# Conditioned transformer block with attention, convolution, pooling and gated feed-forward

A Trainium2 kernel in raw Bass, and a series of changes to it. Each change is traced through the code, then its result is given.

Five instruction streams run in one block and are ordered only by semaphores. The sync engine loads weight units into the three `raw` slots, the pool engine splits each unit into a high and a low part, and the tensor engine multiplies the parts into `psA` and `psB`. The scalar and vector engines empty those results and split activations the same way into `ahi` and `alo`. Attention, convolution and pooling branches run in turn, each gated through `sg` and added into `merged`, and a feed-forward loop of 11 steps and a final normalisation follow. SBUF is a single arena in which successive lists of tensors reuse the same bytes, so a semaphore wait must also stand between the last use of one tensor and the first write of the next.

## The inputs

The reference program's inputs, by name, type and shape:

~~~text
x_prompt: float32 [1, 1024, 1024]
x_sample: float32 [8, 8, 1024]
cache_k: float32 [1, 80, 128, 8, 64]
cache_v: float32 [1, 80, 128, 8, 64]
cache_logf: float32 [1, 80, 128, 8]
state_conv: float32 [1, 8, 2, 512]
state_pool: float32 [1, 8, 15, 512]
page_table: int32 [8, 8]
c_prompt: float32 [1, 1024]
c_sample: float32 [8, 1024]
ada_w: float32 [1, 1024, 6144]
ada_b: float32 [1, 6144]
w_in: float32 [1, 1024, 6664]
b_forget: float32 [1, 8]
conv_w: float32 [1, 3, 512]
pool_w: float32 [1, 4, 128, 128]
pool_scale: float32 [1, 512]
w_br_attn: float32 [1, 512, 1024]
w_br_conv: float32 [1, 512, 1024]
w_br_pool: float32 [1, 512, 1024]
w_o: float32 [1, 1024, 1024]
ln1_g: float32 [1, 1024]
ln1_b: float32 [1, 1024]
w_gate_up: float32 [1, 1024, 5632]
w_down: float32 [1, 2816, 1024]
ln2_g: float32 [1, 1024]
ln2_b: float32 [1, 1024]
~~~

## The kernel

This version passes the check below. Parts that the changes do not touch are left out, as marked.

~~~python
from contextlib import ExitStack
import numpy as np
import concourse.bass as bass
from concourse import mybir
F32 = mybir.dt.float32
F32R = mybir.dt.float32r
I32 = mybir.dt.int32
ALU = mybir.AluOpType
ACT = mybir.ActivationFunctionType
P = 128
D = 1024
KD = D // P
NP = 1024
QT = NP // P
DB, DS = 8, 8
NS = DB * DS
T = 1092
TU = NP + NS
CH = T // 3
SC = NP - 2 * CH
H, HD = 8, 64
HP = H // 2
PAST, PAGE = 1024, 128
NPG = PAST // PAGE
LK = PAST + DS
HALF = 512
NT = HALF // P
POOL_WIN = (2, 4, 8, 16)
PST = 15
LEAD = 16
FF = 2816
FFIT = FF // (2 * P)
OFF_Q, OFF_K, OFF_V, OFF_F = 0, HALF, 2 * HALF, 3 * HALF
OFF_CB = OFF_F + H
OFF_CC, OFF_CH, OFF_P, OFF_G = (OFF_CB + i * HALF for i in (1, 2, 3, 4))
ALPHA = 2 ** 0.25
EPS = 1e-5
NEG = -1.0e30
NCOND = 1 + DB
SH1, SC1, G1, SH2, SC2, G2 = (KD * i for i in range(6))
ADAC = 6 * D // 512
# ... lines 42 to 44 left out
RING = 3
NTILE = 2 * QT
GROUPS = [(r * QT + i, list(range(j, min(j + 4, i + 1))))
          for r in range(2) for i in range(QT) for j in range(0, i + 1, 4)]
NG = len(GROUPS)
LAST_GROUP = [max(g for g, (n, _) in enumerate(GROUPS) if n == t) for t in range(NTILE)]
class Links:
    def __init__(self, eng, sem):
        self.eng, self.sem, self.n, self.off = eng, sem, 0, 0
    def __call__(self, ins):
        ins.then_inc(self.sem, 1)
        self.n += 1
        self.eng.wait_ge(self.sem, self.off + self.n)
    def enter(self, turn, per):
        self.base, self.per, self.off, self.n = self.n, per, turn * per + self.n, 0
    def leave(self, turns):
        assert self.n == self.per, f"{self.n} links in the loop's body, not {self.per}"
        self.off, self.n = 0, self.base + turns * self.per
def build(nc, a, out):
    with ExitStack() as ctx:
        def sem(name):
            return ctx.enter_context(nc.semaphore(name))
        size = (nc.sbuf_bytes_remaining - 64) // 128 * 128
        ctx.enter_context(nc.sbuf_tensor("arena", [P, size // 4], F32))
        base = (nc.sbuf_base - size + 31) // 32 * 32
        class Region:
            def __init__(self, off, size):
                self.off, self.end = off, off + size
            def __call__(self, name, shape, dt=F32):
                o = self.off
                self.off += (4 * int(np.prod(shape[1:])) + 31) // 32 * 32
                assert self.off <= self.end, (name, self.off - self.end)
                return nc.alloc_sbuf_tensor_at(name, shape, dt, offset=o)
        HSZ, MSZ = 4 * 2 * KD * T, 4 * KD * T
# ... lines 79 to 110 left out
        R = Region(r_h, HSZ)
# ... lines 112 to 120 left out
        R = Region(r_a, MSZ)
        ada = [R("ada0", [P, KD, 512]), R("ada1", [P, KD, 512])]
        S = Region(r_s, r_end - r_s)
# ... lines 124 to 128 left out
        R = Region(r_m, MSZ)
# ... lines 130 to 133 left out
        R = Region(r_m, MSZ)
# ... lines 135 to 138 left out
        S = Region(r_s, r_end - r_s)
# ... lines 140 to 144 left out
        R = Region(r_m, MSZ)
        kpage = R("kpage", [P, NPG, HALF])
        kt_s = R("kt_s", [P, HP, LK])
        S = Region(r_s, r_end - r_s)
# ... lines 149 to 153 left out
        S = Region(r_s, r_end - r_s)
        sg = [S("sg0", [P, T]), S("sg1", [P, T])]
        part = [S("part0", [P, T]), S("part1", [P, T])]
        S = Region(r_s, r_end - r_s)
# ... lines 158 to 163 left out
        S = Region(r_s, r_end - r_s)
# ... lines 165 to 169 left out
        S = Region(r_s, r_end - r_s)
# ... lines 171 to 174 left out
        S = Region(r_s, r_end - r_s)
# ... lines 176 to 178 left out
        R = Region(r_h, HSZ)
# ... lines 180 to 183 left out
        def pst_(name, shape):
            return ctx.enter_context(nc.psum_tensor(name, shape, F32))
        psA, psB = pst_("psA", [P, 3, 512]), pst_("psB", [P, 3, 512])
        mi = [pst_("ps6", [P, 512]), pst_("ps7", [P, 512])]
        GP = [psA, psB]
        def cols(ps, n=P):
            return ps[0:n, :, 0:CH]
        def c3(x):
            return x.rearrange("p (c n) -> p c n", c=3)
        def flat(ps):
            return ps[:, :, :].rearrange("p a b -> p (a b)")
        def scratch(name, shape):
            return nc.dram_tensor(name, shape, F32).ap()
        x_keep = scratch("x_keep", [P, KD, T])
        nd_p = scratch("nd_p", [H, NP])
        nd_s = scratch("nd_s", [NS, LK])
        w_in, w_gu, w_dn, w_o = a["w_in"][0], a["w_gate_up"][0], a["w_down"][0], a["w_o"][0]
        names = """c_in vec_in x_in st_in lfp_in bf_in pt_in ada0_in ada1_in ada2_in copied
            consts eye idle c_silu       lfp_tr lfp_copied
            x_tr x_dve x_act x_stored xt_done xt_mod ada_used modrow_done mod_tr mod_done hhi_done hlo_done
            raw0 raw1 raw2 w_split w_used dve_link act_link pool_link
            gemm_done z_done setup_tr setup_copied e_done lf_done lf_tr  lfs_out lfnew_in scan_done nd_out lfo_out
            q_done k_done v_done qhi_done ql_done kv_done kl_done vf_done tok_tr tok_copied
            kst vst vl_done decay_in
            s_done mx_done p_done pn_done tr_done pth_done ptl_done o_done ah_done al_done
            kpg_in vpg_in dec_in vnew_in kt_tr kt_act kt_dve  qbd_done ss_done sm_done se_done sp_done
            pt_tr pt_act pt_dve ov_done om_done fold_done sah_done sal_done pad_done sconst qbd_zero
            cb_done cc_done ch_done cc_copied u_done y_done chi_done clo_done ul_done ul_tr ul_copied ul_out
             pcopied pf_done phi_done plo_done pt2_tr pt2_copied pt2_out  mhi_done mlo_done
               wo_ev xr0_in xr1_in mean_done d_done sq_done var_done ve_done sd_done
            xn_done x1_done h2_done   xa_done
            fg_done fu_done sil_done ft_done fhi_done flo_done dn_done dn_ev dn_part
            gb_in yt_done yv_done ysd_done yn_done yg_done y0_out y1_out y2_out""".split()
        s = {n: sem(n) for n in names}
        for n in ("gA", "gB", "bA", "bB", "sgA", "sgB", "mA", "mB"):
            s[n] = sem(n)
        raw_in = [s["raw0"], s["raw1"], s["raw2"]]
        ada_in = [s["ada0_in"], s["ada1_in"], s["ada2_in"]]
        def x_group(g):
            if g < 2 * KD:
                return xt[:, g // 2, 512 * (g % 2):512 * (g % 2) + 512]
            return xt[:, 4 * (g - 2 * KD):4 * (g - 2 * KD) + 4, NP:TU]
        def x_bank(g):
            ps = psB[:, g % 3, 0:512 if g < 2 * KD else 4 * NS]
            return ps if g < 2 * KD else ps.rearrange("p (a b) -> p a b", b=NS)
        def modrow_copy(act, j):
            act.wait_ge(s["ada_used"], j + 1)
            if j >= 2:
                act.wait_ge(s["mod_tr"], j - 1)
            nc.scalar.copy(modrow[:, j % 2, :], psA[0:NCOND, j % 2, :]).then_inc(s["modrow_done"], 1)
        def h2_high(act, k):
            act.wait_ge(s["h2_done"], k + 1)
            nc.scalar.copy(hhi[:, k, :], tmp[k % 2][:, :]).then_inc(s["hhi_done"], 1)
        def apart(eng):
            eng.sem_inc(s["idle"], 1)
        block = ctx.enter_context(nc.Block())
        @block.sync
        def _(sp):
            def wunit(u, slot, src, shape=None):
                if not isinstance(u, int) or u >= RING:
                    sp.wait_ge(s["w_split"], u - RING + 1)
                    if not isinstance(u, int):
                        apart(sp)
                dst = raw[slot][:, :, :]
                if shape:
                    dst = dst.rearrange("p (k j) n -> p k (j n)", k=shape)
                sp.dma_start(dst, src).then_inc(raw_in[slot], 16)
            def tiles(w, c, n=P):
                return w.rearrange("(k p) n -> p k n", p=P)[:, :, bass.ds(c, n)]
            sp.dma_start(c9[0:1, :], a["c_prompt"]).then_inc(s["c_in"], 16)
            sp.dma_start(c9[1:NCOND, :], a["c_sample"]).then_inc(s["c_in"], 16)
            sp.dma_start(ptab[:, :], a["page_table"].rearrange("b (o n) -> o (b n)", o=1)).then_inc(s["pt_in"], 16)
            sp.dma_start(stok[:, :], a["state_pool"].rearrange("o b t c -> (o b t) c")).then_inc(s["st_in"], 16)
            sp.dma_start(ctok[:, :], a["state_conv"].rearrange("o b t c -> (o b t) c")).then_inc(s["st_in"], 16)
            sp.dma_start(bfor[:, :], a["b_forget"].rearrange("o h -> h o")).then_inc(s["bf_in"], 16)
            xv = a["x_prompt"][0].rearrange("(n p) d -> p n d", p=P)
            for j in range(2):
                sp.dma_start(xtok[:, 4 * j:4 * j + 4, :], xv[:, 4 * j:4 * j + 4, :]).then_inc(s["x_in"], 16)
# ... lines 262 to 269 left out
            def ada_chunk(j):
                if j >= 3:
                    sp.wait_ge(s["ada_used"], j - 2)
                sp.dma_start(ada[j % 3][:, :, :], adav[:, :, 512 * j:512 * j + 512]).then_inc(ada_in[j % 3], 16)
# ... lines 274 to 298 left out
            sp.wait_ge(s["vl_done"], HP)
            sp.wait_ge(s["vst"], 32 * HP)
            sp.wait_ge(s["kst"], 32 * HP)
            sp.wait_ge(s["o_done"], NTILE * HP)
            def sample_loads(b):
# ... lines 304 to 318 left out
            def branch_loads(u0, gate, w):
                with sp.Fori(0, 4) as i:
                    for j in range(2):
                        wunit(i * 3 + (u0 + j), (u0 + j) % RING, tiles(w_in, i * 256 + (OFF_G + gate * D + j * P)))
                    wunit(i * 3 + (u0 + 2), (u0 + 2) % RING, tiles(w, i * 256, 256), 4)
# ... lines 324 to 336 left out
            def ff_cols(u0, slot, i, f):
                for j in range(2):
                    wunit(u0 + j, (slot + j) % RING, tiles(w_gu, i * 256 + (j * FF + f * P)))
            def dn_rows(u0, slot, i):
                rows = w_dn.rearrange("(i k p) n -> i p k n", k=2, p=P)
                for j in range(2):
                    src = rows[bass.ds(i, 1), :, :, j * 512:j * 512 + 512].rearrange("o p k n -> p (o k) n")
                    wunit(u0 + j, (slot + j) % RING, src, 2)
# ... lines 345 to 351 left out
            dn_rows(U_FFE, U_FFE, FFIT - 1)
            sp.wait_ge(s["fg_done"], 2 * FFIT)
            sp.wait_ge(s["fu_done"], 2 * FFIT)
            sp.dma_start(gb[:, 0, :], a["ln2_g"].to_broadcast([P, D])).then_inc(s["gb_in"], 16)
            sp.dma_start(gb[:, 1, :], a["ln2_b"].to_broadcast([P, D])).then_inc(s["gb_in"], 16)
# ... lines 357 to 367 left out
            sp.wait_ge(s["lfs_out"], 16)
            sp.wait_ge(s["kst"], 32 * HP)
            sp.wait_ge(s["vst"], 32 * HP)
            sp.wait_ge(s["ul_out"], 32 * NT)
            sp.wait_ge(s["pt2_out"], 32 * NT)
        @block.gpsimd
        def _(pool):
            link = Links(pool, s["pool_link"])
            link(nc.gpsimd.memset(ident[:, :], 0.0))
            link(nc.gpsimd.affine_select(out=ident[:, :], in_=ident[:, :], compare_op=ALU.not_equal, fill=1.0,
                                         base=0, pattern=[[-1, P]], channel_multiplier=1))
            nc.gpsimd.tensor_copy(identr[:, :], ident[:, :]).then_inc(s["eye"], 1)
            link(nc.gpsimd.memset(fill[:, :], 0.0))
            link(nc.gpsimd.affine_select(out=fill[:, :], in_=fill[:, :], compare_op=ALU.is_ge, fill=NEG,
                                         base=0, pattern=[[-1, P]], channel_multiplier=1))
            nc.gpsimd.tensor_copy(maskr[:, :], fill[:, :]).then_inc(s["eye"], 1)
            nc.gpsimd.memset(zeros[:, :], 0.0).then_inc(s["consts"], 1)
            nc.gpsimd.memset(ones[:, :], 1.0).then_inc(s["consts"], 1)
            def band(x, fill_, lo):
                return nc.gpsimd.affine_select(
                    out=x, in_=x, compare_op=ALU.is_ge, fill=fill_, base=0 if lo else DS - 1,
                    pattern=[[-DS if lo else DS, H]] + ([[0, DS]] if len(x.shape) == 3 else []),
                    channel_multiplier=1 if lo else -1)
# ... lines 391 to 401 left out
            for t in range(LEAD):
                nc.gpsimd.memset(recip[:, t:t + 1], 1.0 / (t + 1)).then_inc(s["consts"], 1)
            def parts(slot, n=8):
                apart(pool)
                link(nc.gpsimd.tensor_copy(whi[slot][:, 0:n, :], raw[slot][:, 0:n, :]))
                nc.gpsimd.tensor_tensor(wlo[slot][:, 0:n, :], raw[slot][:, 0:n, :],
                                        whi[slot][:, 0:n, :].bitcast(F32), ALU.subtract).then_inc(s["w_split"], 1)
            def one(u, n=8):
                pool.wait_ge(raw_in[u % RING], 16 * (u // RING + 1))
                if u >= RING:
                    pool.wait_ge(s["w_used"], u - RING + 1)
                parts(u % RING, n)
            def three(first, turns, extra=None, per=3):
                with pool.Fori(0, turns) as i:
                    link.enter(i, per)
                    for j in range(3):
                        u = first + j
                        pool.wait_ge(raw_in[u % RING], i * 16 + 16 * (u // RING + 1))
                        pool.wait_ge(s["w_used"], i * 3 + (u - RING + 1))
                        parts(u % RING)
                    if extra:
                        extra(i)
                link.leave(turns)
            def values(p):
                pool.wait_ge(s["tok_copied"], p * 2 + 2)
                if not isinstance(p, int):
                    pool.wait_ge(s["o_done"], p * NTILE)
                apart(pool)
                link(nc.gpsimd.tensor_copy(vhi[:, :, :], tok[:, 0:QT, :]))
                nc.gpsimd.tensor_tensor(vlo[:, :, :], tok[:, 0:QT, :], vhi[:, :, :].bitcast(F32),
                                        ALU.subtract).then_inc(s["vl_done"], 1)
            for u_ in range(4):
                one(u_)
            values(0)
            with pool.Fori(1, HP) as p:
                link.enter(p - 1, 4)
                for j in range(3):
                    u_ = U_QKV + j
                    pool.wait_ge(raw_in[u_ % RING], p * 16 + 16 * (u_ // RING + 1))
                    pool.wait_ge(s["w_used"], p * 3 + (u_ - RING + 1))
                    parts(u_ % RING)
                values(p)
            link.leave(HP - 1)
            pool.wait_ge(s["al_done"], NTILE * HP)
            pool.wait_ge(s["kst"], 32 * HP)
            pool.wait_ge(s["vst"], 32 * HP)
            nc.gpsimd.memset(qbd[:, :], 0.0).then_inc(s["qbd_zero"], 1)
            three(U_BRA, 36 // 3)
            for u_ in range(U_POOL, U_POOL + 4):
                one(u_)
            one(U_POOL + 4, NT)
            three(U_BRP, 4)
            for u_ in range(U_WO, U_FF):
                one(u_)
            three(U_FF, 2 * (FFIT - 1))
            for u_ in range(U_FFE, U_END):
                one(u_)
            pool.wait_ge(s["gb_in"], 32)
            for t in range(QT + 1):
                n = P if t < QT else NS
                pool.wait_ge(s["yn_done"], t + 1)
                y = yo[t % 3][0:n, :]
                nc.gpsimd.tensor_tensor(y, y, gb[0:n, 0, :], ALU.mult).then_inc(s["yg_done"], 1)
                pool.wait_ge(s["yg_done"], 2 * t + 1)
                nc.gpsimd.tensor_tensor(y, y, gb[0:n, 1, :], ALU.add).then_inc(s["yg_done"], 1)
        @block.scalar
        def _(act):
            link = Links(act, s["act_link"])
            act.wait_ge(s["c_in"], 32)
            nc.scalar.activation(c9s[:, :], c9[:, :], ACT.Silu).then_inc(s["c_silu"], 1)
            for g in range(1, 18, 2):
                act.wait_ge(s["x_tr"], g + 1)
                nc.scalar.copy(x_group(g), x_bank(g)).then_inc(s["x_act"], 1)
            for j in range(4):
                modrow_copy(act, j)
            act.wait_ge(s["lfp_tr"], 2)
            nc.scalar.copy(lfall[:, 0:PAST], flat(psB)[0:NS, 0:PAST]).then_inc(s["lfp_copied"], 1)
            for k in range(KD):
                act.wait_ge(s["xt_mod"], k + 1)
# ... lines 481 to 510 left out
            for first, last in ((0, 1), (1, HP)):
                with act.Fori(first, last) as p:
# ... lines 513 to 524 left out
                    if first:
                        act.wait_ge(s["vst"], p * 32)
                        act.wait_ge(s["vl_done"], p)
                    token_major(p, psB, 0, "k_prompt", "k_sample", "kst")
                    act.wait_ge(s["v_done"], p + 1)
                    act.wait_ge(s["kl_done"], p + 1)
                    nc.scalar.copy(c3(kv[:, :]), cols(psA)).then_inc(s["vf_done"], 1)
                    act.wait_ge(s["kst"], p * 32 + 32)
                    token_major(p, psA, 1, "v_prompt", "v_sample", "vst")
                    def exp(n):
                        w = (n % QT + 1) * P
                        act.wait_ge(s["mx_done"], p * NTILE + (n + 1))
                        nc.scalar.activation(prob[n % 2][:, 0:w], prob[n % 2][:, 0:w], ACT.Exp, bias=negmax[:, n % 2:n % 2 + 1],
                                             accum_out=rowsum[:, n % 2:n % 2 + 1]).then_inc(s["p_done"], 1)
# ... lines 539 to 550 left out
                    def a_hi(n):
                        r, i = n // QT, n % QT
                        act.wait_ge(s["o_done"], p * NTILE + (n + 1))
                        rows = slice(HD * r, HD * r + HD)
                        nc.scalar.copy(ahi[rows, bass.ds(p, 1), i * P:(i + 1) * P], GP[n % 2][rows, 2:3, 0:P]).then_inc(s["ah_done"], 1)
# ... lines 556 to 572 left out
                act.wait_ge(s["sm_done"], b + 1)
                nc.scalar.activation(decs[:, :], decs[:, :], ACT.Exp, bias=negmax[0:NS, 0:1],
                                     accum_out=rowsum[0:NS, 0:1]).then_inc(s["se_done"], 1)
                act.wait_ge(s["pt_tr"], b * 2 + 1)
                nc.scalar.copy(ptrs[:, 0:NPG, :].rearrange("p a b -> p (a b)"), psB[:, 0, :]).then_inc(s["pt_act"], 1)
                act.wait_ge(s["fold_done"], b + 1)
                nc.scalar.copy(ahi[:, :, bass.ds(b * DS + NP, DS)],
                               psB[:, 1, 128:128 + HP * DS].rearrange("p (a b) -> p a b", a=HP)).then_inc(s["sah_done"], 1)
            def gates(j):
                with act.Fori(0, 4) as i:
                    for x, ps in (("A", psA), ("B", psB)):
                        act.wait_ge(s[f"g{x}"], i + (4 * j + 1))
                        k = "AB".index(x)
                        nc.scalar.activation(c3(sg[k][:, :]), cols(ps), ACT.Sigmoid).then_inc(s[f"sg{x}"], 1)
            gates(0)
            act.wait_ge(s["mA"], 4)
            act.wait_ge(s["mB"], 4)
            with act.Fori(0, NT) as i:
                act.wait_ge(s["cc_done"], i + 1)
                nc.scalar.copy(c3(cc[:, :]), cols(psA)).then_inc(s["cc_copied"], 1)
                act.wait_ge(s["ul_tr"], i + 1)
                nc.scalar.copy(utok[:, :], mi[0][0:18, 0:P]).then_inc(s["ul_copied"], 1)
                act.wait_ge(s["ul_copied"], i + 1)
                act.dma_start(out["conv_prompt"][0, 0][:, bass.ds(i * P, P)], utok[0:2, :]).then_inc(s["ul_out"], 16)
                act.dma_start(out["conv_sample"][0].rearrange("b t c -> (b t) c")[:, bass.ds(i * P, P)], utok[2:18, :]).then_inc(s["ul_out"], 16)
                act.wait_ge(s["y_done"], i + 1)
                nc.scalar.copy(ahi[:, bass.ds(i, 1), :], yc[:, None, :]).then_inc(s["chi_done"], 1)
                act.wait_ge(s["ul_out"], i * 32 + 32)
            act.wait_ge(s["clo_done"], NT)
            gates(1)
            act.wait_ge(s["mA"], 8)
            act.wait_ge(s["mB"], 8)
            for g in range(NT):
                act.wait_ge(s["gemm_done"], 1 + g + 1)
                if g:
                    act.wait_ge(s["pf_done"], g)
                    act.wait_ge(s["pt2_tr"], g)
                nc.scalar.copy(c3(pb[:, LEAD:LEAD + T]), cols(GP[g % 2])).then_inc(s["pcopied"], 1)
                act.wait_ge(s["pt2_tr"], g + 1)
                if g:
                    act.wait_ge(s["pt2_out"], 32 * g)
                link(nc.scalar.copy(ptok[0:PST, 0, :], mi[0][0:PST, 0:P]))
                nc.scalar.copy(ptok[:, 1, :], mi[0][0:NS, P:2 * P]).then_inc(s["pt2_copied"], 1)
                act.wait_ge(s["pt2_copied"], g + 1)
                act.dma_start(out["pool_prompt"][0, 0][:, g * P:(g + 1) * P], ptok[0:PST, 0, :]).then_inc(s["pt2_out"], 16)
                act.dma_start(out["pool_sample"][0, :, PST - DS:PST, g * P:(g + 1) * P], ptok[:, 1, :]).then_inc(s["pt2_out"], 16)
                act.wait_ge(s["pf_done"], g + 1)
                nc.scalar.copy(ahi[:, g, :], yp[:, :]).then_inc(s["phi_done"], 1)
            for g in range(NT):
                act.wait_ge(s["gemm_done"], 5 + g + 1)
                nc.scalar.activation(c3(ahi[:, g, :]), cols(GP[g % 2]), ACT.Copy,
                                     scale=vecs[:, V_PS + g:V_PS + g + 1]).then_inc(s["mhi_done"], 1)
            act.wait_ge(s["plo_done"], NT)
            gates(2)
            act.wait_ge(s["gA"], 12)
            act.wait_ge(s["gB"], 12)
            for k in range(KD):
                act.wait_ge(s["mB" if k % 2 else "mA"], 8 + k // 2 + 1)
                nc.scalar.copy(hhi[:, k, :], merged[:, k, :]).then_inc(s["hhi_done"], 1)
            act.wait_ge(s["mB"], 12)
            act.wait_ge(s["mA"], 12)
            for k in range(KD):
                if k >= 2:
                    act.wait_ge(s["wo_ev"], k - 1)
                act.dma_start(xr[k % 2][:, :], x_keep[:, k, :]).then_inc(s[f"xr{k % 2}_in"], 16)
            for k in range(KD):
                act.wait_ge(s["d_done"], k + 1)
                if k >= 2:
# ... lines 641 to 651 left out
            def silu(i, k):
                n = 2 * i + (k + 1)
                act.wait_ge(s["fg_done"], n)
                if not isinstance(i, int) or i:
                    act.wait_ge(s["ft_done"], n - 2)
                nc.scalar.activation(c3(sil[k][:, :]), cols(psA), ACT.Silu).then_inc(s["sil_done"], 1)
            def f_high(i, k):
                n = 2 * i + (k + 1)
                act.wait_ge(s["ft_done"], n)
                if not isinstance(i, int) or i:
                    act.wait_ge(s["dn_done"], KD * i)
                nc.scalar.copy(ahi[:, k, :], ft[k][:, :]).then_inc(s["fhi_done"], 1)
            silu(0, 0)
            f_high(0, 0)
# ... lines 666 to 677 left out
        def _(dve):
            link = Links(dve, s["dve_link"])
            V = nc.vector
            def per_batch(m):
                return m[:, :, 1:NCOND, None].to_broadcast([P, m.shape[1], DB, DS])
            def modulate(k, x, y, shift, scale):
                link(V.tensor_tensor(y[:, NP:TU].rearrange("p (b t) -> p b t", b=DB),
                                     x[:, NP:TU].rearrange("p (b t) -> p b t", b=DB),
                                     mod[:, scale + k, 1:NCOND, None].to_broadcast([P, DB, DS]), ALU.mult))
                link(V.tensor_tensor(y[:, NP:TU].rearrange("p (b t) -> p b t", b=DB),
                                     y[:, NP:TU].rearrange("p (b t) -> p b t", b=DB),
                                     mod[:, shift + k, 1:NCOND, None].to_broadcast([P, DB, DS]), ALU.add))
                return V.tensor_scalar(y[:, 0:NP], x[:, 0:NP], mod[:, scale + k, 0:1], mod[:, shift + k, 0:1],
                                       ALU.mult, ALU.add)
# ... lines 692 to 706 left out
            def mod_chunk(j):
                dve.wait_ge(s["mod_tr"], j + 1)
                V.tensor_tensor(mod[:, 4 * j:4 * j + 4, :], mi[j % 2][:, 0:4 * NCOND].rearrange("p (a b) -> p a b", a=4),
                                vecs[:, V_ADA + 4 * j:V_ADA + 4 * j + 4, None].to_broadcast([P, 4, NCOND]),
                                ALU.add).then_inc(s["mod_done"], 1)
# ... lines 712 to 717 left out
            dve.wait_ge(s["x_dve"], 9)
            dve.wait_ge(s["eye"], 2)
            dve.wait_ge(s["lfp_copied"], 1)
            for k in range(KD):
                modulate(k, xt[:, k, :], xt[:, k, :], SH1, SC1).then_inc(s["xt_mod"], 1)
# ... lines 723 to 739 left out
            dve.wait_ge(s["lf_done"], 1)
            dve.wait_ge(s["consts"], 2)
            V.tensor_tensor_scan(z8[:, 0:NP], ones[0:H, 0:1].to_broadcast([H, NP]), nl8[:, 0:NP], 0.0,
                                 ALU.mult, ALU.subtract).then_inc(s["scan_done"], 1)
            dve.wait_ge(s["lfnew_in"], 16 * DB)
            dve.wait_ge(s["lfp_copied"], 1)
            V.tensor_tensor_scan(dsamp[:, :], ones[0:NS, 0:1].to_broadcast([NS, LK]), lfall[:, :], 0.0,
                                 ALU.mult, ALU.subtract).then_inc(s["scan_done"], 1)
# ... lines 748 to 774 left out
                    def normalise(n):
                        w = (n % QT + 1) * P
                        dve.wait_ge(s["p_done"], p * NTILE + (n + 1))
                        link(V.reciprocal(rowinv[:, n % 2:n % 2 + 1], rowsum[:, n % 2:n % 2 + 1]))
                        V.tensor_scalar(prob[n % 2][:, 0:w], prob[n % 2][:, 0:w], rowinv[:, n % 2:n % 2 + 1], None,
                                        ALU.mult).then_inc(s["pn_done"], 1)
                    def pt_low(n):
                        for g, (t, blocks) in enumerate(GROUPS):
                            if t == n:
                                w = len(blocks) * P
                                dve.wait_ge(s["pth_done"], p * NG + (g + 1))
                                hi = pthi[g % 3][:, 0:len(blocks), :].bitcast(F32).rearrange("p a b -> p (a b)")
                                V.tensor_tensor(ptlo[g % 3][:, 0:len(blocks), :].rearrange("p a b -> p (a b)"),
                                                mi[g % 2][:, 0:w], hi, ALU.subtract).then_inc(s["ptl_done"], 1)
                    def a_low(n):
                        r, i = n // QT, n % QT
                        rows = slice(HD * r, HD * r + HD)
                        dve.wait_ge(s["ah_done"], p * NTILE + (n + 1))
                        V.tensor_tensor(alo[rows, bass.ds(p, 1), i * P:(i + 1) * P], GP[n % 2][rows, 2:3, 0:P],
                                        ahi[rows, bass.ds(p, 1), i * P:(i + 1) * P].bitcast(F32),
                                        ALU.subtract).then_inc(s["al_done"], 1)
# ... lines 796 to 809 left out
            dve.wait_ge(s["qbd_zero"], 1)
            dve.wait_ge(s["kst"], 32 * HP)
            dve.wait_ge(s["vst"], 32 * HP)
            with dve.Fori(0, DB) as b:
                link.enter(b, 3)
# ... lines 815 to 860 left out
            branch(0)
            dve.wait_ge(s["mA"], 4)
            dve.wait_ge(s["mB"], 4)
            link(V.memset(u[:, 0:2], 0.0))
            link(V.memset(yc[:, TU:T], 0.0))
            with dve.Fori(0, NT) as i:
                link.enter(i, 9)
                def tap(k):
                    return vecs[:, bass.ds(i + (V_CW + 4 * k), 1)]
# ... lines 870 to 882 left out
                                                op0=ALU.mult, op1=ALU.add))
                    link(V.scalar_tensor_tensor(out=ysmp, in0=us[:, :, k:k + DS], scalar=tap(k), in1=ysmp,
                                                op0=ALU.mult, op1=ALU.add))
                dve.wait_ge(s["cb_done"], i + 1)
                V.tensor_tensor(c3(yc[:, :]), cols(psA), c3(yc[:, :]), ALU.mult).then_inc(s["y_done"], 1)
                dve.wait_ge(s["chi_done"], i + 1)
                V.tensor_tensor(alo[:, bass.ds(i, 1), :], yc[:, None, :], ahi[:, bass.ds(i, 1), :].bitcast(F32),
                                ALU.subtract).then_inc(s["clo_done"], 1)
                dve.wait_ge(s["clo_done"], i + 1)
                dve.wait_ge(s["ul_tr"], i + 1)
            link.leave(NT)
            branch(1)
            dve.wait_ge(s["mA"], 8)
            dve.wait_ge(s["mB"], 8)
            link(V.memset(ps0[:, :, 0:1], 0.0))
            link(V.memset(pb[:, 0:LEAD], 0.0))
            link(V.memset(yp[:, TU:T], 0.0))
            dve.wait_ge(s["consts"], 2 + LEAD)
            for g, win in enumerate(POOL_WIN):
                link(V.tensor_copy(ps0[:, :, 1:1 + PST], pst[:, g, :].rearrange("p (b t) -> p b t", b=DB)))
                dve.wait_ge(s["pcopied"], g + 1)
                new = pb[:, LEAD + NP:LEAD + TU].rearrange("p (b t) -> p b t", b=DB)
                link(V.tensor_copy(ps0[:, :, LEAD:], new))
                x, xs = pb, ps0
                for k, (y, ys) in enumerate(((w1, ps1), (w2, ps2), (w1, ps1), (w2, ps2))[:g + 1]):
                    d = 2 ** k
                    lo = 2 * d - 1
                    link(V.tensor_tensor(y[:, lo:LEAD + NP], x[:, lo:LEAD + NP], x[:, lo - d:LEAD + NP - d], ALU.add))
                    link(V.tensor_tensor(ys[:, :, lo:], xs[:, :, lo:], xs[:, :, lo - d:LEAD + DS - d], ALU.add))
                    x, xs = y, ys
                if g:
                    dve.wait_ge(s["phi_done"], g)
                link(V.scalar_tensor_tensor(out=yp[:, 0:NP], in0=x[:, LEAD:LEAD + NP], scalar=1.0 / win,
                                            in1=pb[:, LEAD:LEAD + NP], op0=ALU.mult, op1=ALU.subtract))
                link(V.tensor_tensor(x[:, LEAD:LEAD + win - 1], x[:, LEAD:LEAD + win - 1], recip[:, 0:win - 1], ALU.mult))
# ... lines 918 to 921 left out
                dve.wait_ge(s["phi_done"], g + 1)
                V.tensor_tensor(alo[:, g, :], yp[:, :], ahi[:, g, :].bitcast(F32), ALU.subtract).then_inc(s["plo_done"], 1)
                dve.wait_ge(s["plo_done"], g + 1)
            for g in range(NT):
                dve.wait_ge(s["mhi_done"], g + 1)
                V.scalar_tensor_tensor(out=c3(alo[:, g, :]), in0=cols(GP[g % 2]), scalar=vecs[:, V_PS + g:V_PS + g + 1],
                                       in1=c3(ahi[:, g, :].bitcast(F32)), op0=ALU.mult, op1=ALU.subtract).then_inc(s["mlo_done"], 1)
            branch(2)
            dve.wait_ge(s["mA"], 12)
            dve.wait_ge(s["mB"], 12)
            for k in range(KD):
                dve.wait_ge(s["hhi_done"], KD + k + 1)
# ... lines 934 to 971 left out
            def product(i, k):
                n = 2 * i + (k + 1)
                dve.wait_ge(s["fu_done"], n)
                dve.wait_ge(s["sil_done"], n)
                if not isinstance(i, int) or i:
                    dve.wait_ge(s["flo_done"], n - 2)
                V.tensor_tensor(c3(ft[k][:, :]), cols(psB), c3(sil[k][:, :]), ALU.mult).then_inc(s["ft_done"], 1)
            def f_low(i, k):
                dve.wait_ge(s["fhi_done"], 2 * i + (k + 1))
                V.tensor_tensor(alo[:, k, :], ft[k][:, :], ahi[:, k, :].bitcast(F32), ALU.subtract).then_inc(s["flo_done"], 1)
            def down(i):
                for t in range(KD):
                    ps = GP[t % 2]
                    dve.wait_ge(s["dn_done"], i * KD + (t + 1))
                    acc = merged[:, t, :]
                    g2 = mod[:, G2 + t, 0:1]
                    V.scalar_tensor_tensor(out=acc[:, 0:2 * CH].rearrange("p (c n) -> p c n", c=2), in0=ps[:, 0:2, 0:CH], scalar=g2,
                                           in1=acc[:, 0:2 * CH].rearrange("p (c n) -> p c n", c=2),
                                           op0=ALU.mult, op1=ALU.add).then_inc(s["dn_part"], 1)
                    V.scalar_tensor_tensor(out=acc[:, 2 * CH:NP], in0=ps[:, 2, 0:SC], scalar=g2, in1=acc[:, 2 * CH:NP],
                                           op0=ALU.mult, op1=ALU.add).then_inc(s["dn_part"], 1)
                    V.tensor_tensor(t64[:, t % 2, :].rearrange("p (b t) -> p b t", b=DB),
                                    ps[:, 2, SC:SC + NS].rearrange("p (b t) -> p b t", b=DB),
                                    mod[:, G2 + t, 1:NCOND, None].to_broadcast([P, DB, DS]), ALU.mult).then_inc(s["dn_ev"], 1)
                    dve.wait_ge(s["dn_ev"], i * KD + (t + 1))
                    V.tensor_tensor(acc[:, NP:TU], acc[:, NP:TU], t64[:, t % 2, :], ALU.add).then_inc(s["dn_part"], 1)
            product(0, 0)
            f_low(0, 0)
            product(0, 1)
            f_low(0, 1)
            with dve.Fori(1, FFIT) as i:
# ... lines 1003 to 1006 left out
                f_low(i, 1)
                dve.wait_ge(s["dn_part"], i * (3 * KD))
            down(FFIT - 1)
            dve.wait_ge(s["dn_part"], 3 * KD * FFIT)
            def finish(t):
                n = P if t < QT else NS
# ... lines 1013 to 1030 left out
        def _(pe):
# ... lines 1032 to 1047 left out
            def unit(u):
                pe.wait_ge(s["w_split"], u + 1)
            def used():
                pe.drain().then_inc(s["w_used"], 1)
            pe.wait_ge(s["eye"], 2)
            pe.wait_ge(s["c_silu"], 1)
            for k in range(KD):
                m = tr(mi[0][:, k * NCOND:(k + 1) * NCOND], c9s[:, k * P:(k + 1) * P], ident[0:NCOND, 0:NCOND])
# ... lines 1056 to 1077 left out
            def ada_mm(j):
                pe.wait_ge(ada_in[j % 3], 16 * (j // 3 + 1))
                if j >= 2:
                    pe.wait_ge(s["modrow_done"], j - 1)
                for k in range(KD):
                    m = mm(psA[0:NCOND, j % 2, :], ct[:, k, :], ada[j % 3][:, k, :], start=k == 0, stop=k == KD - 1)
                m.then_inc(s["ada_used"], 1)
            def ada_tr(j):
                pe.wait_ge(s["modrow_done"], j + 1)
                if j >= 2:
                    pe.wait_ge(s["mod_done"], j - 1)
                for k in range(4):
                    m = tr(mi[j % 2][:, k * NCOND:(k + 1) * NCOND], modrow[:, j % 2, k * P:(k + 1) * P], ident[0:NCOND, 0:NCOND])
                m.then_inc(s["mod_tr"], 1)
            def ada_run(j0, j1):
                for j in range(j0, j1 + 1):
                    if j < j1:
                        ada_mm(j)
                    if j > j0:
                        ada_tr(j - 1)
# ... lines 1098 to 1101 left out
            for j in range(2):
                for g in range(4 * j, 4 * j + 4):
                    m = tr(psB[0:NS, j, (g % 4) * P:(g % 4 + 1) * P], lfpast[:, g, :, :].rearrange("p b h -> p (b h)"), ident[:, :])
                m.then_inc(s["lfp_tr"], 1)
            ada_run(4, ADAC)
            pe.wait_ge(s["hlo_done"], KD)
# ... lines 1108 to 1116 left out
            pe.wait_ge(s["z_done"], 1)
            pe.wait_ge(s["lfp_copied"], 1)
            for first, last in ((0, 1), (1, HP)):
                with pe.Fori(first, last) as p:
# ... lines 1121 to 1131 left out
                    def token_major(ps, which):
                        for n in range(QT):
                            m = tr(ps[:, n // 4, (n % 4) * P:(n % 4 + 1) * P], kv[:, n * P:(n + 1) * P], ident[:, :])
                        m.then_inc(s["tok_tr"], 1)
                        tr(ps[0:NS, 2, 0:P], kv[:, NP:TU], ident[:, :]).then_inc(s["tok_tr"], 1)
# ... lines 1137 to 1169 left out
                    def values(n):
                        o = GP[n % 2][:, 2, 0:P]
                        if n >= 2:
                            pe.wait_ge(s["al_done"], p * NTILE + (n - 1))
                        if n == 0:
                            pe.wait_ge(s["vl_done"], p + 1)
                        for g, (t, blocks) in enumerate(GROUPS):
                            if t != n:
                                continue
                            pe.wait_ge(s["ptl_done"], p * NG + (g + 1))
                            for j, kb in enumerate(blocks):
                                mm(o, vhi[:, kb, :], pthi[g % 3][:, j, :], start=kb == 0, stop=False)
                                mm(o, vhi[:, kb, :], ptlo[g % 3][:, j, :], start=False, stop=False)
                                m = mm(o, vlo[:, kb, :], pthi[g % 3][:, j, :], start=False, stop=kb == n % QT)
                        m.then_inc(s["o_done"], 1)
# ... lines 1185 to 1227 left out
            def branch(j, u0, free_a, free_b, ready):
                with pe.Fori(0, 4) as i:
# ... lines 1230 to 1240 left out
                    used()
                    pe.wait_ge(s["mA"], i + (4 * j + 1))
                    pe.wait_ge(s["mB"], i + (4 * j + 1))
            branch(0, U_BRA, (s["ss_done"], DB), (s["sal_done"], DB), ((s["sal_done"], DB), (s["pad_done"], 2)))
            with pe.Fori(0, NT) as i:
# ... lines 1246 to 1258 left out
            for g in range(NT):
# ... lines 1260 to 1268 left out
                tr(mi[0][0:PST, 0:P], pb[:, LEAD + NP - PST:LEAD + NP], ident[:, :])
                tr(mi[0][0:NS, P:2 * P], pb[:, LEAD + NP:LEAD + TU], ident[:, :]).then_inc(s["pt2_tr"], 1)
            unit(U_POOL + NT)
            for g in range(NT):
                if g >= 2:
                    pe.wait_ge(s["mlo_done"], g - 1)
                pe.wait_ge(s["plo_done"], g + 1)
                gemm(0, (U_POOL + NT) % RING, GP[g % 2], [(g, g)], ahi, alo, done=s["gemm_done"])
            used()
# ... lines 1278 to 1295 left out
            def hidden(i, k, u0, slot):
                n = 2 * i + (k + 1)
                unit(u0)
                gemm(0, slot % RING, psA, all_k, done=s["fg_done"])
                used()
                unit(u0 + 1)
                gemm(0, (slot + 1) % RING, psB, all_k, done=s["fu_done"])
                used()
            def downs(i, u0, slot):
                for h in range(2):
                    unit(u0 + h)
                    for t in range(4 * h, 4 * h + 4):
                        if t < 2:
                            pe.wait_ge(s["sil_done" if t == 0 else "ft_done"], 2 * i + 3 if not (isinstance(i, int) and i == FFIT - 1) else 2 * FFIT)
                        else:
                            pe.wait_ge(s["dn_ev"], i * KD + (t - 1))
                        if t == 0:
                            pe.wait_ge(s["flo_done"], 2 * i + 2)
                        gemm(0, (slot + h) % RING, GP[t % 2], [(k * 4 + t % 4, k) for k in range(2)], ahi, alo, done=s["dn_done"])
                    used()
            pe.wait_ge(s["hlo_done"], 3 * KD)
            hidden(0, 0, U_FF0, U_FF0)
            pe.wait_ge(s["sil_done"], 1)
            pe.wait_ge(s["ft_done"], 1)
            hidden(0, 1, U_FF0 + 2, U_FF0 + 2)
            with pe.Fori(1, FFIT) as i:
                u0 = i * 6 + (U_FF - 6)
                pe.wait_ge(s["sil_done"], 2 * i)
                pe.wait_ge(s["ft_done"], 2 * i)
                hidden(i, 0, u0, U_FF)
                downs(i - 1, u0 + 2, U_FF + 2)
                pe.wait_ge(s["dn_ev"], i * KD)
                hidden(i, 1, u0 + 4, U_FF + 4)
            downs(FFIT - 1, U_FFE, U_FFE)
            pe.wait_ge(s["dn_part"], 3 * KD * FFIT)
            for t in range(QT + 1):
                n = P if t < QT else NS
# ... lines 1333 to 1337 left out
_INS = ["x_prompt", "x_sample", "cache_k", "cache_v", "cache_logf", "state_conv", "state_pool", "page_table", "c_prompt",
        "c_sample", "ada_w", "ada_b", "w_in", "b_forget", "conv_w", "pool_w", "pool_scale", "w_br_attn", "w_br_conv",
        "w_br_pool", "w_o", "ln1_g", "ln1_b", "w_gate_up", "w_down", "ln2_g", "ln2_b"]
_OUTS = {
# ... lines 1342 to 1347 left out
def kernel(**inputs):
# ... lines 1349 to 1352 left out
    for name in _INS:
        x = np.ascontiguousarray(inputs[name])
        arrays[f"in_{name}"] = x
        a[name] = nc.dram_tensor(f"in_{name}", x.shape, mybir.dt.from_np(x.dtype), kind="ExternalInput").ap()
    out = {n: nc.dram_tensor(f"out_{n}", sh, F32, kind="ExternalOutput").ap() for n, sh in _OUTS.items()}
# ... lines 1358 to 1361 left out
~~~

## The check

Each version is built for the chip and then run in the instruction-level simulator with its race detector on. The run must end, and the outputs must be finite and agree with the reference within bounds. A version can fail by a data race (a PSUM bank conflict among them), a semaphore race, a deadlock, NaN or inf, wrong values, a read of memory that it has not written, or a refusal by the build. The simulator fills memory that was never written with NaN and refuses most reads of bytes that still belong to an earlier tile.

## Change 1, to the kernel above

~~~diff
--- before.py
+++ after.py
@@ -235,7 +235,7 @@
             act.wait_ge(s["h2_done"], k + 1)
             nc.scalar.copy(hhi[:, k, :], tmp[k % 2][:, :]).then_inc(s["hhi_done"], 1)
         def apart(eng):
-            eng.sem_inc(s["idle"], 1)
+            eng.wait_ge(s["eye"], 2)
         block = ctx.enter_context(nc.Block())
         @block.sync
         def _(sp):
@@ -895,7 +895,6 @@
             dve.wait_ge(s["mA"], 8)
             dve.wait_ge(s["mB"], 8)
             link(V.memset(ps0[:, :, 0:1], 0.0))
-            link(V.memset(pb[:, 0:LEAD], 0.0))
             link(V.memset(yp[:, TU:T], 0.0))
             dve.wait_ge(s["consts"], 2 + LEAD)
             for g, win in enumerate(POOL_WIN):
~~~

The change makes `apart` wait for `eye` to reach 2 instead of incrementing `idle`, and deletes the vector engine's memset of `pb[:, 0:LEAD]`. Two things are to be checked: whether `eye` reaches 2 without needing progress from an engine that waits in `apart`, and whether `pb[:, 0:LEAD]` holds zeros whenever the window sums into `w1` read it.

Both increments of `eye` sit on the pool engine's own copies into `identr` and `maskr`. They stand before the first `parts`, and the instructions ahead of them wait only through `link`, on the pool's own `pool_link`. So `eye` reaches 2 without progress from `sp` or from any later pool instruction, and `apart` holds nobody for good.

`LEAD` is 16 and `T` is 1092. Act's copy fills `pb[:, LEAD:LEAD + T]`, columns 16 to 1107, while columns 0 to 15 belonged to the deleted memset. On the first turn `g` and `k` are 0, `x` is `pb`, and `d` and `lo` are 1. The first sum into `w1` therefore reads `pb` columns 1 to 1039 and 0 to 1038.

The arena's lists restart at the same offset, as in `S = Region(r_s, r_end - r_s)`, which also places `sg0`. Columns 0 to 15 thus hold nothing of `pb`, only an earlier tensor's bytes or memory never written, and the check fails the read either way. A chip would be harmed too: column 16 of `w1`, the first prompt position, adds column 15 of `pb`.

Verdict: it reads memory that it has not written, or goes out of bounds.

Result: the version read memory that it had not written, or went out of bounds.

~~~text
RuntimeError: Attempt to read data for sbuf tensor pb_138 (id: 96) accessed memory that's potentially conflicting with
  - sg0_128 (line 77, 
~~~

## Change 2, to the kernel above

~~~diff
--- before.py
+++ after.py
@@ -199,7 +199,7 @@
         nd_s = scratch("nd_s", [NS, LK])
         w_in, w_gu, w_dn, w_o = a["w_in"][0], a["w_gate_up"][0], a["w_down"][0], a["w_o"][0]
         names = """c_in vec_in x_in st_in lfp_in bf_in pt_in ada0_in ada1_in ada2_in copied
-            consts eye idle c_silu       lfp_tr lfp_copied
+            consts eye c_silu       lfp_tr lfp_copied
             x_tr x_dve x_act x_stored xt_done xt_mod ada_used modrow_done mod_tr mod_done hhi_done hlo_done
             raw0 raw1 raw2 w_split w_used dve_link act_link pool_link
             gemm_done z_done setup_tr setup_copied e_done lf_done lf_tr  lfs_out lfnew_in scan_done nd_out lfo_out
@@ -235,15 +235,13 @@
             act.wait_ge(s["h2_done"], k + 1)
             nc.scalar.copy(hhi[:, k, :], tmp[k % 2][:, :]).then_inc(s["hhi_done"], 1)
         def apart(eng):
-            eng.sem_inc(s["idle"], 1)
+            eng.wait_ge(s["eye"], 2)
         block = ctx.enter_context(nc.Block())
         @block.sync
         def _(sp):
             def wunit(u, slot, src, shape=None):
                 if not isinstance(u, int) or u >= RING:
                     sp.wait_ge(s["w_split"], u - RING + 1)
-                    if not isinstance(u, int):
-                        apart(sp)
                 dst = raw[slot][:, :, :]
                 if shape:
                     dst = dst.rearrange("p (k j) n -> p k (j n)", k=shape)
@@ -622,7 +620,6 @@
                 act.wait_ge(s["gemm_done"], 5 + g + 1)
                 nc.scalar.activation(c3(ahi[:, g, :]), cols(GP[g % 2]), ACT.Copy,
                                      scale=vecs[:, V_PS + g:V_PS + g + 1]).then_inc(s["mhi_done"], 1)
-            act.wait_ge(s["plo_done"], NT)
             gates(2)
             act.wait_ge(s["gA"], 12)
             act.wait_ge(s["gB"], 12)
~~~

The change drops the `idle` semaphore, makes `apart` wait on `eye`, removes its call from `wunit`, and deletes act's wait on `plo_done` before `gates(2)`. Two things are to be checked: whether `gates(2)` writes `sg` only after the subtractions counted by `plo_done` have read `yp`, and whether each looped load in `wunit` overwrites a `raw` slot only after `w_split` covers its last use.

The subtraction into `alo[:, g, :]` reads `yp` and raises `plo_done`, four times, once for each entry of `POOL_WIN`; `NT` is also 4. The tensor engine runs `pe.wait_ge(s["plo_done"], g + 1)` before each of four multiplies that signal `gemm_done`. Act waits for `gemm_done` at `5 + g + 1`, counts 6 to 9, after an earlier loop that used 2 to 5. Count 9 comes from the fourth multiply, which started with `plo_done` at 4. The Trainium skill's PSUM page calls the ScalarE queue strict FIFO, so the sigmoids of `gates(2)` come behind that wait and behind all four reads of `yp`.

`wunit` keeps `sp.wait_ge(s["w_split"], u - RING + 1)`. With `RING` at 3, unit u reuses the slot of unit u-3, and a count of u-2 covers units 0 to u-3. Each unit raises `w_split` once, on the `wlo` subtraction, and `link` has already closed the `whi` copy, so both reads of `raw` precede the load. The removed call added only an increment after that wait. In `parts`, `apart` now waits on two increments from the head of the pool's own stream.

Verdict: it passes the check.

Result: the version passed the check.

## Change 3, on top of change 2

This one passes the check and is taken as given; later changes start from it.

~~~diff
--- before.py
+++ after.py
@@ -620,6 +620,7 @@
                 act.wait_ge(s["gemm_done"], 5 + g + 1)
                 nc.scalar.activation(c3(ahi[:, g, :]), cols(GP[g % 2]), ACT.Copy,
                                      scale=vecs[:, V_PS + g:V_PS + g + 1]).then_inc(s["mhi_done"], 1)
+            act.wait_ge(s["plo_done"], NT)
             gates(2)
             act.wait_ge(s["gA"], 12)
             act.wait_ge(s["gB"], 12)
~~~

## Change 4, on top of change 3

~~~diff
--- before.py
+++ after.py
@@ -212,7 +212,7 @@
              pcopied pf_done phi_done plo_done pt2_tr pt2_copied pt2_out  mhi_done mlo_done
                wo_ev xr0_in xr1_in mean_done d_done sq_done var_done ve_done sd_done
             xn_done x1_done h2_done   xa_done
-            fg_done fu_done sil_done ft_done fhi_done flo_done dn_done dn_ev dn_part
+            fg_done fu_done sil_done ft_done fhi_done flo_done dn_done dn_ev dn_part acc_done
             gb_in yt_done yv_done ysd_done yn_done yg_done y0_out y1_out y2_out""".split()
         s = {n: sem(n) for n in names}
         for n in ("gA", "gB", "bA", "bB", "sgA", "sgB", "mA", "mB"):
@@ -583,8 +583,6 @@
                         k = "AB".index(x)
                         nc.scalar.activation(c3(sg[k][:, :]), cols(ps), ACT.Sigmoid).then_inc(s[f"sg{x}"], 1)
             gates(0)
-            act.wait_ge(s["mA"], 4)
-            act.wait_ge(s["mB"], 4)
             with act.Fori(0, NT) as i:
                 act.wait_ge(s["cc_done"], i + 1)
                 nc.scalar.copy(c3(cc[:, :]), cols(psA)).then_inc(s["cc_copied"], 1)
~~~

The change adds a semaphore name, `acc_done`, to the list and removes act's waits for `mA` and `mB` to reach 4 after `gates(0)`. Two things are to be checked: whether the longer list in `names` still fits the semaphores available to the build, and whether act's first copy into `cc`, behind `cc_done`, follows `branch(0)`'s last use of any shared `sg` or `part` bytes.

The list in the version it starts from holds 147 names, and the loop over `"gA"` to `"mB"` adds 8, for 155 semaphores. `acc_done` makes 156. The Trainium skill's overview page gives 256 hardware semaphores per NeuronCore, and the list stays below that, though some of the 256 are reserved. The diff adds a name and attaches no increment or wait to it, so every other count is as it was.

After `gates(0)`, act's next instruction is the copy of `psA` into `cc` behind `act.wait_ge(s["cc_done"], i + 1)`. That copy takes a projection, a product of the tensor engine, whose loop `with pe.Fori(0, NT) as i:` stands after its `branch(0, ...)`. Each of the branch's four trips ends with `pe.wait_ge(s["mA"], i + (4 * j + 1))` and the same for `mB`. With `j` at 0 and `i` at 3, both thresholds are 4, the counts of the deleted waits. `mA` and `mB` count finished merges, the gated writes into `merged`, so each count comes after the reads of `sg`. The first convolution product cannot start before all eight are done, so act's copy into `cc` comes after them.

Verdict: it passes the check.

Result: the version passed the check.
